# A change to a kernel

A Trainium2 kernel in raw Bass. Each change is traced through the code before it is run; then its result is given, and at the end why.

## The inputs

From the reference program:

~~~python
D_MODEL = 1024
BATCH = 1
SEQ = 2048
DEPTH = 1
CHUNK = 64
ROPE_THETA = 10000.0
EPS = 1e-6
NEG_INF = -1e30
ATT_HEAD_DIM = 64
ATT_WIDTH = D_MODEL // 2
ATT_HEADS = ATT_WIDTH // ATT_HEAD_DIM
ATT_KV_HEADS = ATT_HEADS // 4
ATT_GROUP = ATT_HEADS // ATT_KV_HEADS
KV_WIDTH = ATT_KV_HEADS * ATT_HEAD_DIM
WINDOW = 128
WINDOW_CHUNKS = WINDOW // CHUNK
WIN_KEYS = WINDOW_CHUNKS * CHUNK
HGRN_WIDTH = D_MODEL - ATT_WIDTH
HGRN_EXPAND = 128
HGRN_HEADS = HGRN_WIDTH // HGRN_EXPAND
HGRN_HEAD_K = HGRN_EXPAND
HGRN_HEAD_V = HGRN_WIDTH // HGRN_HEADS
D_MIX = ATT_WIDTH + HGRN_WIDTH
_IN_SIZES = (ATT_WIDTH, KV_WIDTH, KV_WIDTH, ATT_WIDTH,
             HGRN_WIDTH, HGRN_WIDTH, HGRN_WIDTH, HGRN_WIDTH)
P_IN = int(sum(_IN_SIZES))
SPLIT_POINTS = tuple(int(v) for v in np.cumsum(_IN_SIZES)[:-1])
kernel_name = "hybrid_swa_sink_hgrn2_block"
_drawn_inputs = setup_inputs
def setup_inputs(seed: int = 0) -> dict:
    key = jax.random.key(seed)
    ks = jax.random.split(key, 8)
    x = jax.random.normal(ks[0], (BATCH, SEQ, D_MODEL), jnp.float32)
    w_norm_pre = 1.0 + 0.01 * jax.random.normal(ks[1], (DEPTH, D_MODEL), jnp.float32)
    w_in = jax.random.normal(ks[2], (DEPTH, D_MODEL, P_IN), jnp.float32) * D_MODEL ** -0.5
    attn_sinks = 0.5 * jax.random.normal(ks[3], (DEPTH, ATT_HEADS), jnp.float32)
    hgrn_lb = 0.1 * jax.random.normal(ks[4], (DEPTH + 1, HGRN_WIDTH), jnp.float32)
    hgrn_norm = 1.0 + 0.01 * jax.random.normal(ks[5], (DEPTH, HGRN_HEAD_V), jnp.float32)
    w_out = jax.random.normal(ks[6], (DEPTH, D_MIX, D_MODEL), jnp.float32) * D_MIX ** -0.5
    w_norm_post = 1.0 + 0.01 * jax.random.normal(ks[7], (DEPTH, D_MODEL), jnp.float32)
    return {"x": x, "w_norm_pre": w_norm_pre, "w_in": w_in, "attn_sinks": attn_sinks,
            "hgrn_lb": hgrn_lb, "hgrn_norm": hgrn_norm, "w_out": w_out,
            "w_norm_post": w_norm_post}
def setup_inputs(seed=0):
    import zlib
    import numpy as np
    out = dict(_drawn_inputs(seed))
    spreads = {}
    factors = {'w_norm_pre': 3.397, 'attn_sinks': 64.0, 'hgrn_norm': 37.797, 'w_norm_post': 46.243}
    for name, (base, spread) in spreads.items():
        noise = np.random.default_rng([zlib.crc32(name.encode()), seed]).standard_normal(out[name].shape)
        drawn = base * np.exp(spread * noise) if base else spread * noise
        out[name] = __import__('jax').numpy.asarray(drawn.astype(out[name].dtype))
    for name, factor in factors.items():
        out[name] = (out[name] * factor).astype(out[name].dtype)
    return out
~~~

## The kernel

This version passes the check below. Parts that the changes do not touch are left out, as marked.

~~~python
import math
from contextlib import ExitStack
import numpy as np
import concourse.bass as bass
from concourse import mybir
FP32 = mybir.dt.float32
FP32R = mybir.dt.float32r
INT32 = mybir.dt.int32
ALU = mybir.AluOpType
ACT = mybir.ActivationFunctionType
AX = mybir.AxisListType
P = 128
SEQ, D_MODEL = 2048, 1024
N = 512
TILES = SEQ // N
KT = D_MODEL // P
CHUNK = 64
CHUNKS = N // CHUNK
PAIRS = N // P
HEADS = 4
QT = 4
# ... lines 22 to 25 left out
K_TILE, V_TILE = 0, 1
# ... lines 27 to 30 left out
ROPE_TILES = [K_TILE] + [Q0 + j for j in range(QT)]
# ... lines 32 to 36 left out
SCORES0 = Z0 + 3
PAIR0 = H0 + 3
# ... lines 39 to 41 left out
XSUM = 2
def forget(h):
    return H0 + 4 * h
def query(h):
    return H0 + 4 * h + 1
def value(h):
    return H0 + 4 * h + 2
def gate(h):
    return H0 + 4 * h + 3
# ... lines 51 to 60 left out
        self.sem, self.per_tile = sem, per_tile
    def start(self, engine):
        engine.sem_inc(self.sem, self.per_tile)
    def after(self, tile, i):
        assert -self.per_tile <= i < self.per_tile
        return tile * self.per_tile + (self.per_tile + i + 1)
def hybrid_block(nc, x, x_rows, weights, cos, sin, vectors, w_post, squares, out):
    ctx = ExitStack()
    with ctx:
        def sb(name, shape, dt=FP32):
            return ctx.enter_context(nc.sbuf_tensor(name, [P] + shape, dt))
# ... lines 72 to 75 left out
        mix_hi, mix_lo = sb("mix_hi", [KT, N], FP32R), sb("mix_lo", [KT, N], FP32R)
# ... lines 77 to 79 left out
        queries = q_gate[:, 0:QT, :].rearrange("p q n -> p (q n)").rearrange(
            "p (h c j n) -> p h c j n", h=2, c=CHUNKS, j=2)
        k_t = sb("k_t", [2, CHUNK + N])
        v_t = sb("v_t", [CHUNK + N])
# ... lines 84 to 104 stand in the diff
        first_mask = sb("first_mask", [P])
        w_post_t = sb("w_post_t", [2, N])
# ... lines 107 to 122 stand in the diff
        def acc(w):
            return bank[w % 3]
        y_bank = (score_b, bank[2], bank[0], bank[1]), (probs_b, att_b, tok_b, pair_b)
        x_first = [sem(f"x_first{k}") for k in range(0, KT, 2)]
# ... lines 127 to 131 left out
        def count(name, per_tile):
            return Count(sem(name), per_tile)
# ... lines 134 to 166 stand in the diff
        y_scaled, finished_pool = count("y_scaled", 2), count("finished_pool", 2)
# ... lines 168 to 171 left out
            engine.wait_ge(*loaded(w_loaded[RAW_SLOT[w]], RAW_USES[RAW_SLOT[w]], tile, w // RAW_SLOTS))
# ... lines 173 to 186 stand in the diff
        @block.sync
        def _(sp):
# ... lines 189 to 223 left out
            sp.wait_ge(stored[0], 32 * (TILES + 1))
# ... lines 225 to 236 stand in the diff
                stationary, moving = ((w_hi, h_hi), (w_lo, h_hi), (w_hi, h_lo))[part]
                mm = pe.matmul(acc(w)[:, :], stationary[:, s, k, :], moving[:, k, :],
# ... lines 239 to 241 left out
            def out_product(half, k, b, part):
                w = OUT0 + 4 * half + k // 2
                mix, weight = ((mix_hi, w_hi), (mix_lo, w_hi), (mix_hi, w_lo))[part]
                mm = pe.matmul(y_bank[half][b][:, :], mix[:, k, b * P:(b + 1) * P],
# ... lines 246 to 250 left out
            def scores(t, c):
# ... lines 252 to 256 left out
                for b in range(4):
                    g, hp = b // 2, b % 2
                    mm = pe.matmul(score_b[:, pair(b)], queries[:, hp, c, :, :].rearrange("p j n -> p (j n)"),
                                   k_t[:, g, chunk(c, 2)], start=True, stop=True)
                mm.then_inc(scored.sem, 1)
            def turn(t, c):
# ... lines 263 to 265 left out
                for b in range(4):
                    mm = pe.transpose(probs_b[:, pair(b)], probs[:, c % 2, b, :], ident)
                mm.then_inc(turned.sem, 1)
            def weigh(t, c):
                pe.wait_ge(p_turned.sem, p_turned.after(t, c))
                for g in range(2):
# ... lines 272 to 330 stand in the diff
                    if w < 3:
# ... lines 332 to 341 left out
                step = 3 * (KT - 1)
# ... lines 343 to 355 left out
                for b in range(4):
                    for part in range(3):
                        mm = out_product(0, KT - 1, b, part)
                for w in range(4):
                    pe.wait_ge(lo_split.sem, lo_split.after(t, OUT0 + 4 + w))
                    for b in range(4):
                        for k in (2 * w, 2 * w + 1):
                            for part in range(3):
                                mm = out_product(1, k, b, part)
                    if w < 3:
# ... lines 366 to 373 stand in the diff
            for i in range(2):
                act.dma_start(sq_in[:, i, :], squares[:, i * P:(i + 1) * P]).then_inc(stored[1], 16)
            links = [0]
            def then(tile, instruction):
                instruction.then_inc(act_step.sem, 1)
                act.wait_ge(act_step.sem, act_step.after(tile, links[0]))
                links[0] += 1
# ... lines 381 to 404 left out
            def rstd(tile, src, dst, width, bias=eps[:, :]):
                then(tile, act.activation(dst, src, ACT.Ln, scale=1.0 / width, bias=bias))
                return act.activation(dst, dst, ACT.Exp, scale=-0.5)
# ... lines 408 to 433 left out
            for h in range(2):
                act.dma_start(w_post_t[:, h, :], w_post[:, h * N:(h + 1) * N]).then_inc(stored[0], 16)
            act.wait_ge(dve_setup, 2)
# ... lines 437 to 455 stand in the diff
                        for w in split_at(s):
                            split_hi(t + w // WT, w % WT)
                    if s - 1 in ROPE_TILES:
                        r = ROPE_TILES.index(s - 1)
                        src, dst = ((f_a, f_b), (f_c, f_d))[r % 2]
# ... lines 461 to 466 left out
                    if kind == 0:
                        act.wait_ge(tile_read.sem, tile_read.after(t, forget(h)))
# ... lines 469 to 485 stand in the diff
                        gate_second(t, z)
                    if kind == 0:
                        act.wait_ge(f_arg.sem, f_arg.after(t, h))
# ... lines 489 to 498 stand in the diff
                        exp_scores(t, c)
# ... lines 500 to 509 stand in the diff
                    if s in XSQ:
# ... lines 511 to 520 left out
                for b, cols in ((0, (0, 1)), (1, (0, 1)), (2, (0, 1)), (3, (0,)), (3, (1,))):
# ... lines 522 to 525 left out
                    act.dma_start(out[bass.ds(t * N + b * P, P), cols[0] * N:(cols[-1] + 1) * N].rearrange("p (h n) -> p h n", n=N),
                                  q_gate[:, 2 * b + cols[0]:2 * b + cols[-1] + 1, :]).then_inc(stored[b // 2], 16)
# ... lines 528 to 534 stand in the diff
            def then(tile, instruction):
                instruction.then_inc(dve_step.sem, 1)
                dve.wait_ge(dve_step.sem, dve_step.after(tile, links[0]))
                links[0] += 1
            def low_h(tile, k):
# ... lines 540 to 548 stand in the diff
            dve.memset(v_t[:, 0:CHUNK], 0.0)
            dve.memset(a_t[:, :], 0.0)
# ... lines 551 to 584 left out
            def per_chunk(ap):
                return ap.rearrange("p (c n) -> p c n", n=CHUNK)
            def rope_copy(t, r):
# ... lines 588 to 594 stand in the diff
                a, b = ((f_a, f_b), (f_c, f_d))[r % 2]
# ... lines 596 to 602 left out
                if r == 0:
                    for g in range(2):
                        rows = slice(64 * g, 64 * g + 64)
                        last = dve.tensor_tensor(k_t[rows, g, CHUNK:], a[rows, :], b[rows, :], ALU.add)
                else:
                    dve.wait_ge(stored[0], t * 32 + 32)
                    last = dve.tensor_tensor(queries[:, (r - 1) // 2, :, (r - 1) % 2, :], per_chunk(a[:, :]),
                                             per_chunk(b[:, :]), ALU.add)
                last.then_inc(roped.sem, 1)
            def gate_scale(t, w, i):
                dve.wait_ge(tile_done.sem, tile_done.after(t, w))
                dve.wait_ge(gate_done.sem, gate_done.after(t, i - 1))
                dve.tensor_tensor(g_b[:, :], acc(w)[:, :], x_scale[:, :], ALU.mult).then_inc(tile_read.sem, 1)
            def gate_first(t, i):
                dve.wait_ge(gate_ln.sem, gate_ln.after(t, i))
# ... lines 618 to 631 stand in the diff
                dve.wait_ge(scored.sem, scored.after(t, c))
# ... lines 633 to 641 left out
            def softmax_sums(t, c):
                dve.wait_ge(p_exp.sem, p_exp.after(t, c))
                dve.wait_ge(p_normed.sem, p_normed.after(t, c - 1))
# ... lines 645 to 665 stand in the diff
                    if kind == 3:
# ... lines 667 to 673 stand in the diff
                        rope_copy(t, ROPE_TILES.index(s - 1))
                    if s - 1 == V_TILE:
                        dve.wait_ge(tile_done.sem, tile_done.after(t, V_TILE))
                        dve.wait_ge(x_rstd.sem, x_rstd.after(t, 0))
# ... lines 678 to 699 stand in the diff
                        rope_turn(t, ROPE_TILES.index(s - 2))
                    if 0 <= c < CHUNKS:
# ... lines 702 to 704 left out
                    if kind == 0:
                        dve.wait_ge(f_ln.sem, f_ln.after(t, h_of))
# ... lines 707 to 727 stand in the diff
                                                  ALU.mult, ALU.add))
# ... lines 729 to 736 stand in the diff
                        gates = q_gate[:, QT:, chunk(c - 1)]
                        dve.wait_ge(weighed.sem, weighed.after(t, c - 1))
                        if c == 1:
                            dve.wait_ge(gate_done.sem, gate_done.after(t, QT - 1))
                        dve.tensor_tensor(gates, att_b[:, 0:2 * P].rearrange("p (j n) -> p j n", j=QT), gates,
                                          ALU.mult).then_inc(gated.sem, 1)
                        if c == CHUNKS:
                            dve.tensor_copy(k_t[:, :, 0:CHUNK], k_t[:, :, N:])
# ... lines 745 to 751 stand in the diff
                        dve.tensor_scalar(y_bias[:, :], y_sq[:, 0:4], 1.0 / D_MODEL, EPS, ALU.mult, ALU.add).then_inc(y_biased.sem, 1)
                for b in range(4):
# ... lines 754 to 758 left out
                    for half in range(b in Y_POOL, 2):
                        y = q_gate[:, 2 * b + half, :]
                        dve.scalar_tensor_tensor(y, y, y_scale[:, b:b + 1], x_in[:, 2 * b + half, :], ALU.mult, ALU.add).then_inc(finished.sem, 1)
# ... lines 762 to 768 stand in the diff
                pool.wait_ge(hi_split.sem, hi_split.after(tile, w))
                s = SPLIT_SLOT[w]
                pool.tensor_tensor(w_lo[:, s, :, :], w_raw[:, RAW_SLOT[w], :, :], w_hi[:, s, :, :], ALU.subtract).then_inc(lo_split.sem, 1)
# ... lines 772 to 781 left out
            for i in range(1, FIRST_POOL):
# ... lines 783 to 785 left out
                pool.tensor_tensor(x_sq[:, :], x_sq[:, :] if i > 1 else q_gate[:, FIRST_SQUARES[0], :],
# ... lines 787 to 821 stand in the diff
                    y = q_gate[:, 2 * b, :]
                    pool.wait_ge(y_rstd.sem, y_rstd.after(t, b))
                    pool.tensor_tensor(y, y, y_scale[:, b:b + 1].broadcast_to([P, N]), ALU.mult).then_inc(y_scaled.sem, 1)
                    pool.wait_ge(y_scaled.sem, y_scaled.after(t, b // 2))
                    pool.tensor_tensor(y, y, x_in[:, 2 * b, :], ALU.add).then_inc(finished_pool.sem, 1)
def weight_tiles(w_in, w_out):
    head = lambda start, j: slice(start + 64 * j, start + 64 * j + 64)
    starts = np.cumsum([0, 512, 128, 128, 512, 512, 512, 512])
    q_a, k_a, v_a, z_a, q_r, f_r, i_r, z_r = (int(v) for v in starts)
# ... lines 831 to 871 left out
~~~

## The check

Each version is built for the chip and then run in the instruction-level simulator with its race detector on. The run must end, and the outputs must be finite and agree with the reference within bounds. A version can fail by a data race, a semaphore race, a deadlock, NaN or inf, wrong values, a read of memory that it has not written, or a refusal by the build. The simulator fills memory that was never written with NaN and refuses most reads of bytes that still belong to an earlier tile.

## Change 1, to the kernel above

~~~diff
--- before.py
+++ after.py
@@ -84,21 +84,19 @@
         cos_t, sin_t = sb("cos_t", [N]), sb("sin_t", [N])
         f_a, f_b, f_c, f_d = (sb(f"f_{c}", [N]) for c in "abcd")
         g_a, g_b = sb("g_a", [N]), sb("g_b", [N])
-        q_dec = sb("q_dec", [PAIRS, 3, CHUNK])
-        k_end = sb("k_end", [PAIRS, 3, CHUNK])
-        k_dec = sb("k_dec", [N])
+        q_mid, k_mid = sb("q_mid", [N]), sb("k_mid", [N])
         v_r, z_r, h_mix = sb("v_r", [N]), sb("z_r", [N]), sb("h_mix", [N])
         probs = sb("probs", [2, 4, P])
         probs_t = sb("probs_t", [N])
         v_tok = sb("v_tok", [P])
-        kv_tok = sb("kv_tok", [2, P])
-        a_t = sb("a_t", [P])
-        o_tok = sb("o_tok", [P])
+        kv_tok = sb("kv_tok", [2, N])
+        a_t = sb("a_t", [N])
         carry = sb("carry", [HEADS, P])
-        ring = sb("ring", [2, P])
+        read_state = sb("read_state", [PAIRS, P])
         x_sq, x_acc, x_scale = sb("x_sq", [N]), sb("x_acc", [N]), sb("x_scale", [N])
         reset = sb("reset", [N])
-        ones = sb("ones", [P])
+        ones_r = sb("ones_r", [P], FP32R)
+        ones = ones_r[:, :].bitcast(FP32)
         sq_in = sb("sq_in", [2, P])
         ident = sq_in[:, 0, :]
         causal = sq_in[:, 1, :].bitcast(INT32)
@@ -107,16 +105,20 @@
         vec = sb("vec", [KT + 1 + 2 * HEADS + 4])
         w_pre, w_head = vec[:, 0:KT], vec[:, KT:KT + 1]
         lb_in, sink_in = vec[:, KT + 1:KT + 1 + 2 * HEADS], vec[:, KT + 1 + 2 * HEADS:]
-        lb, lb_rest = sb("lb", [HEADS]), sb("lb_rest", [HEADS])
-        lb_e = sb("lb_e", [2 * HEADS])
-        lb_m = sb("lb_m", [HEADS])
+        bounds = sb("bounds", [5 * HEADS])
+        lb, lb_rest = bounds[:, 0:HEADS], bounds[:, HEADS:2 * HEADS]
+        lb_e, lb_m = bounds[:, 2 * HEADS:4 * HEADS], bounds[:, 4 * HEADS:]
         sink8 = sb("sink8", [4])
-        g_last = sb("g_last", [CHUNKS])
-        decay, pair_decay = sb("decay", [2, CHUNKS]), sb("pair_decay", [2, PAIRS])
-        top, s_max, s_sum, s_inv = (sb(n, [4]) for n in ("top", "s_max", "s_sum", "s_inv"))
-        sink_d = sb("sink_d", [4])
-        o_sq = sb("o_sq", [1])
-        y_sq, y_bias, y_scale = sb("y_sq", [8]), sb("y_bias", [4]), sb("y_scale", [4])
+        g_mid = sb("g_mid", [PAIRS])
+        to_mid, to_end = sb("to_mid", [2, PAIRS]), sb("to_end", [2, PAIRS])
+        to_next = sb("to_next", [PAIRS - 1])
+        s_stats = sb("s_stats", [5, 4])
+        top, s_max, s_sum, s_inv, sink_d = (s_stats[:, i, :] for i in range(5))
+        o_sq, o_scale = v_r, v_r
+        o_sq_hi, o_sq_lo = mix_hi[:, KT - 1, :], mix_lo[:, KT - 1, :]
+        pair_state = h_mix[:, :].rearrange("p (q n) -> p q n", q=PAIRS)
+        y_stats = sb("y_stats", [16])
+        y_sq, y_bias, y_scale = y_stats[:, 0:8], y_stats[:, 8:12], y_stats[:, 12:16]
         eps = sb("eps", [1])
         bank = [ctx.enter_context(nc.psum_tensor(f"bank{i}", [P, N], FP32)) for i in range(8)]
         score_b, probs_b, att_b, tok_b, pair_b = bank[3:]
@@ -134,33 +136,32 @@
         tile_done = count("tile_done", WT - 2)
         x_summed, y_done = count("x_summed", 1), count("y_done", 8)
         scored, turned, weighed = (count(n, CHUNKS) for n in ("scored", "turned", "weighed"))
-        G = HEADS * PAIRS
-        to_tok, a_u, o_done, o_turned = (count(n, G) for n in ("to_tok", "a_u", "o_done", "o_turned"))
+        k_turned, v_turned, a_done, u_done = (count(n, HEADS) for n in ("k_turned", "v_turned", "a_done", "u_done"))
+        o_done, o_summed = count("o_done", HEADS), count("o_summed", HEADS)
         hi_split = count("hi_split", WT)
         gate_ln, gate_sig = (count(n, QT + HEADS) for n in ("gate_ln", "gate_sig"))
-        f_ln, f_sig, f_log, f_exp, f_end = (count(n, HEADS) for n in ("f_ln", "f_sig", "f_log", "f_exp", "f_end"))
+        f_ln, f_sig, f_log, f_exp = (count(n, HEADS) for n in ("f_ln", "f_sig", "f_log", "f_exp"))
         p_exp, p_turned = count("p_exp", CHUNKS), count("p_turned", CHUNKS)
-        kv_ready, o_normed = count("kv_ready", G), count("o_normed", G)
+        k_ready, v_ready, o_squared, o_rstd = (count(n, HEADS) for n in ("k_ready", "v_ready", "o_squared", "o_rstd"))
         mixa_hi, mixh_hi = count("mixa_hi", QT), count("mixh_hi", HEADS)
         x_squared, h_hi_done = count("x_squared", KT), count("h_hi_done", KT)
         y_squared, x_rstd, y_rstd = count("y_squared", 8), count("x_rstd", 1), count("y_rstd", 4)
-        act_step = count("act_step", 2 * (QT + HEADS) + 2 * HEADS + 3 * HEADS * PAIRS + 1 + 4)
+        act_step = count("act_step", 2 * (QT + HEADS) + 2 * HEADS + HEADS + 1 + 4)
         tile_read = count("tile_read", OUT0)
         roped = count("roped", len(ROPE_TILES))
         gate_arg = count("gate_arg", QT + HEADS)
-        f_gate, f_scan, f_rel = (count(n, HEADS) for n in ("f_gate", "f_scan", "f_rel"))
-        a_masked, state_done, mixed = (count(n, G) for n in ("a_masked", "state_done", "mixed"))
-        head_mixed = count("head_mixed", HEADS)
+        f_gate, f_scan = count("f_gate", HEADS), count("f_scan", HEADS)
+        a_masked, state_done, o_gated, head_mixed = (count(n, HEADS) for n in ("a_masked", "state_done", "o_gated", "head_mixed"))
         m_sub, p_inv, gated = (count(n, CHUNKS) for n in ("m_sub", "p_inv", "gated"))
         h_lo_done = count("h_lo_done", KT)
         gate_done = count("gate_done", QT + HEADS)
         f_arg, f_d_scaled = count("f_arg", HEADS), count("f_d_scaled", HEADS)
         y_read, y_biased, finished = count("y_read", 8), count("y_biased", 1), count("finished", 8 - len(Y_POOL))
-        dve_step = count("dve_step", 1 + len(ROPE_TILES) + CHUNKS * 4 + 1 + HEADS * 2)
+        dve_step = count("dve_step", 1 + len(ROPE_TILES) + CHUNKS * 4 + 1 + HEADS * 8)
         dve_setup, lb_step = sem("dve_setup"), sem("lb_step")
         act_setup, sum_step, vec_loaded = sem("act_setup"), sem("sum_step"), sem("vec_loaded")
         lo_split = count("lo_split", WT)
-        k_dec_done, k_chunk_end, k_end_done = (count(n, HEADS) for n in ("k_dec_done", "k_chunk_end", "k_end_done"))
+        k_mid_done, o_low = count("k_mid_done", HEADS), count("o_low", HEADS)
         p_normed = count("p_normed", CHUNKS)
         mixa_lo, mixh_lo = count("mixa_lo", QT), count("mixh_lo", HEADS)
         x_added = count("x_added", KT - 1)
@@ -173,14 +174,7 @@
         def chunk(c, n=1):
             return slice(c * CHUNK, (c + n) * CHUNK)
         def by_pair(ap):
-            return ap.rearrange("p (q c n) -> p q c n", q=PAIRS, c=2)
-        def decays(h, i):
-            d = decay[:, h % 2, :].rearrange("p (q c) -> p q c", c=2)[:, :, i]
-            return d.unsqueeze(2).broadcast_to([P, PAIRS, CHUNK])
-        def states(g):
-            h, p = divmod(g, PAIRS)
-            return (carry[:, h, :] if p == 0 else ring[:, (p - 1) % 2, :],
-                    carry[:, h, :] if p == PAIRS - 1 else ring[:, p % 2, :])
+            return ap.rearrange("p (q n) -> p q n", q=PAIRS)
         def pair(p):
             return slice(p * P, (p + 1) * P)
         block = ctx.enter_context(nc.Block())
@@ -225,12 +219,12 @@
             sp.wait_ge(stored[1], 48 * TILES + 32)
         @block.tensor
         def _(pe):
-            for c in (tile_done, x_summed, y_done, scored, turned, weighed, to_tok, a_u, o_done, o_turned):
+            for c in (tile_done, x_summed, y_done, scored, turned, weighed, k_turned, v_turned, a_done, u_done, o_done, o_summed):
                 c.start(pe)
             def sum_x(tile):
                 pe.wait_ge(y_read.sem, y_read.after(tile, -4))
                 pe.wait_ge(x_added.sem, x_added.after(tile, KT - 2))
-                pe.matmul(probs_b[:, :], ones[:, :], x_acc[:, :], start=True, stop=True).then_inc(x_summed.sem, 1)
+                pe.matmul(probs_b[:, :], ones, x_acc[:, :], start=True, stop=True).then_inc(x_summed.sem, 1)
             def products(w, m, last):
                 k, part = m // 3, m % 3
                 s = SPLIT_SLOT[w]
@@ -272,59 +266,64 @@
                     mm = pe.matmul(att_b[64 * g:64 * g + 64, 0:2 * P], v_tok[:, 64 * g:64 * g + 64],
                                    probs_t[:, 2 * P * g:2 * P * (g + 1)], start=True, stop=True)
                 mm.then_inc(weighed.sem, 1)
-            def pair_to_tok(t, g):
-                h, p = divmod(g, PAIRS)
-                if p == 0:
-                    pe.wait_ge(k_end_done.sem, k_end_done.after(t, h))
-                    pe.wait_ge(tile_read.sem, tile_read.after(t, value(h)))
-                pe.transpose(tok_b[:, 0:P], k_end[:, p, 1:3, :].rearrange("p c n -> p (c n)"), ident)
-                pe.transpose(tok_b[:, P:2 * P], v_r[:, pair(p)], ident).then_inc(to_tok.sem, 1)
-            def pair_products(t, g):
-                h, p = divmod(g, PAIRS)
-                if p == 0:
-                    pe.wait_ge(k_dec_done.sem, k_dec_done.after(t, h))
-                pe.wait_ge(mixed.sem, mixed.after(t, g - 1))
-                pe.wait_ge(kv_ready.sem, kv_ready.after(t, g))
-                pe.matmul(pair_b[:, 0:P].rearrange("p (c n) -> p c n", c=2), k_dec[:, pair(p)], q_dec[:, p, 0::2, :],
-                          start=True, stop=True)
-                pe.matmul(pair_b[0:CHUNK, CHUNK:P], k_end[:, p, 0, :], q_dec[:, p, 2, :], start=True, stop=True)
-                pe.matmul(pair_b[:, P:2 * P], kv_tok[:, 0, :], kv_tok[:, 1, :], start=True, stop=True).then_inc(a_u.sem, 1)
-            def pair_out(t, g):
-                o = tok_b[:, 2 * P:3 * P]
-                pe.wait_ge(a_masked.sem, a_masked.after(t, g))
-                pe.matmul(o, a_t[:, :], kv_tok[:, 1, :], start=True, stop=False, skip_group_check=True)
-                pe.matmul(o, q_dec[:, g % PAIRS, 0:2, :].rearrange("p c n -> p (c n)"), states(g)[0],
-                          start=False, stop=True, skip_group_check=True).then_inc(o_done.sem, 1)
-            def pair_turn(t, g):
-                pe.wait_ge(state_done.sem, state_done.after(t, g))
-                pe.wait_ge(o_normed.sem, o_normed.after(t, g))
-                pe.transpose(pair_b[:, 3 * P:4 * P], o_tok[:, :], ident).then_inc(o_turned.sem, 1)
+            def head_turn(t, h):
+                pe.wait_ge(k_mid_done.sem, k_mid_done.after(t, h))
+                pe.wait_ge(o_rstd.sem, o_rstd.after(t, h - 1))
+                for p in range(PAIRS):
+                    mm = pe.transpose(tok_b[:, pair(p)], k_mid[:, pair(p)], ident)
+                mm.then_inc(k_turned.sem, 1)
+                pe.wait_ge(tile_read.sem, tile_read.after(t, value(h)))
+                pe.wait_ge(o_gated.sem, o_gated.after(t, h - 1))
+                for p in range(PAIRS):
+                    mm = pe.transpose(pair_b[:, pair(p)], v_r[:, pair(p)], ident)
+                mm.then_inc(v_turned.sem, 1)
+            def head_products(t, h):
+                pe.wait_ge(v_ready.sem, v_ready.after(t, h))
+                for p in range(PAIRS):
+                    mm = pe.matmul(pair_b[:, pair(p)], k_mid[:, pair(p)], q_mid[:, pair(p)], start=True, stop=True)
+                mm.then_inc(a_done.sem, 1)
+                pe.wait_ge(k_ready.sem, k_ready.after(t, h))
+                for p in range(PAIRS):
+                    mm = pe.matmul(tok_b[:, pair(p)], kv_tok[:, 0, pair(p)], kv_tok[:, 1, pair(p)], start=True, stop=True)
+                mm.then_inc(u_done.sem, 1)
+            def head_out(t, h):
+                pe.wait_ge(a_masked.sem, a_masked.after(t, h))
+                pe.wait_ge(state_done.sem, state_done.after(t, h))
+                for p in range(PAIRS):
+                    pe.matmul(pair_b[:, pair(p)], kv_tok[:, 1, pair(p)], a_t[:, pair(p)],
+                              start=True, stop=False, skip_group_check=True)
+                    mm = pe.matmul(pair_b[:, pair(p)], read_state[:, p, :], q_mid[:, pair(p)],
+                                   start=False, stop=True, skip_group_check=True)
+                mm.then_inc(o_done.sem, 1)
+            def head_sum(t, h):
+                pe.wait_ge(o_low.sem, o_low.after(t, h))
+                pe.matmul(tok_b[:, :], ones_r[:, :], o_sq_hi, start=True, stop=False, skip_group_check=True)
+                pe.matmul(tok_b[:, :], ones_r[:, :], o_sq_lo, start=False, stop=True,
+                          skip_group_check=True).then_inc(o_summed.sem, 1)
             def between(t, w, m):
-                g = w - PAIR0
                 c = w - SCORES0
-                if m == 0 and 1 <= g <= G:
-                    pair_out(t, g - 1)
                 if m == 0 and w == XSUM:
                     pe.wait_ge(stored[1], 32)
+                    sum_x(t)
                 if m == 4:
                     if 0 <= c < CHUNKS:
                         scores(t, c)
                     if 1 <= c <= CHUNKS:
                         turn(t, c - 1)
-                if m == 8:
-                    if 1 <= g <= G:
-                        pair_turn(t, g - 1)
-                    if 0 <= g < G:
-                        pair_to_tok(t, g)
+                for h in range(HEADS):
+                    if w == gate(h) and m == 9:
+                        head_turn(t, h)
+                    if w == gate(h) and m == 21:
+                        head_products(t, h)
+                    if w == gate(h) + 1 and m == 9:
+                        head_out(t, h)
+                    if w == gate(h) + 2 and m == 9:
+                        head_sum(t, h)
                 if m == 12 and 1 <= c <= CHUNKS:
                     weigh(t, c - 1)
-                if m == 0 and w == XSUM:
-                    sum_x(t)
-                if m == 16 and 0 <= g < G:
-                    pair_products(t, g)
             pe.wait_ge(dve_setup, 1)
             for i in range(4):
-                pe.matmul(tok_b[:, :], ones[:, :], reset[:, :], start=True, stop=True)
+                pe.matmul(tok_b[:, :], ones, reset[:, :], start=True, stop=True)
             with pe.Fori(0, TILES) as t:
                 for w in range(OUT0):
                     pe.wait_ge(lo_split.sem, lo_split.after(t, w))
@@ -366,8 +365,8 @@
                         mm.then_inc(tile_done.sem, 1)
         @block.scalar
         def _(act):
-            for c in (hi_split, gate_ln, gate_sig, f_ln, f_sig, f_log, f_exp, f_end, p_exp, p_turned, kv_ready,
-                      o_normed, mixa_hi, mixh_hi, x_squared, h_hi_done, y_squared, x_rstd, y_rstd, act_step):
+            for c in (hi_split, gate_ln, gate_sig, f_ln, f_sig, f_log, f_exp, p_exp, p_turned, k_ready, v_ready,
+                      o_squared, o_rstd, mixa_hi, mixh_hi, x_squared, h_hi_done, y_squared, x_rstd, y_rstd, act_step):
                 c.start(act)
             act.dma_start(vec[:, :], vectors).then_inc(vec_loaded, 16)
             act.preload_act_table_set("natural_log_exp_and_others")
@@ -437,19 +436,20 @@
             act.activation(lb_e[:, :], lb_e[:, :], ACT.Exp).then_inc(act_setup, 1)
             with act.Fori(0, TILES) as t:
                 for s in range(WT):
-                    g, c = s - PAIR0, s - SCORES0
+                    c = s - SCORES0
                     h, kind = divmod(s - 1 - H0, 4) if H0 < s <= OUT0 else (0, None)
                     z = s - 1 - Z0 if 0 <= s - 1 - Z0 < QT else None
                     if s == XSUM:
                         act.wait_ge(x_summed.sem, x_summed.after(t, 0))
                         rstd(t, probs_b[:, :], x_scale[:, :], D_MODEL).then_inc(x_rstd.sem, 1)
-                    if 1 <= g <= G:
-                        o = tok_b[:, 2 * P:3 * P]
-                        act.wait_ge(o_done.sem, o_done.after(t, g - 1))
-                        act.wait_ge(o_turned.sem, o_turned.after(t, g - 2))
-                        then(t, act.activation(o_tok[:, :], o, ACT.Square, accum_out=o_sq[:, :]))
-                        then(t, rstd(t, o_sq[:, :], o_sq[:, :], P))
-                        act.activation(o_tok[:, :], o, ACT.Copy, scale=o_sq[:, :]).then_inc(o_normed.sem, 1)
+                    for head in range(HEADS):
+                        if s == gate(head) + 2:
+                            act.wait_ge(o_done.sem, o_done.after(t, head))
+                            act.activation(o_sq_hi, pair_b[:, :], ACT.Square)
+                            act.activation(o_sq[:, :], pair_b[:, :], ACT.Square).then_inc(o_squared.sem, 1)
+                        if s == gate(head) + 3:
+                            act.wait_ge(o_summed.sem, o_summed.after(t, head))
+                            rstd(t, tok_b[:, :], o_scale[:, :], P).then_inc(o_rstd.sem, 1)
                     for k in H_PARTS.get(s, ()):
                         round_h(t + 1, k)
                     if s == K_TILE + 1:
@@ -469,17 +469,21 @@
                         log1p_exp(t, f_b[:, :], f_a[:, :]).then_inc(f_ln.sem, 1)
                     if kind == 1:
                         act.wait_ge(f_scan.sem, f_scan.after(t, h))
-                        act.activation(f_d[:, :], f_c[:, :], ACT.Exp)
-                        act.activation(f_b[:, :], f_c[:, :], ACT.Exp, scale=-1.0).then_inc(f_exp.sem, 1)
+                        act.activation(f_b[:, :], f_c[:, :], ACT.Exp, scale=-1.0)
+                        act.activation(to_mid[:, h % 2, :], g_mid[:, :], ACT.Exp)
+                        act.activation(to_end[:, h % 2, :], by_pair(f_c[:, :])[:, :, P - 1], ACT.Exp)
+                        act.activation(f_d[:, :], f_c[:, :], ACT.Exp).then_inc(f_exp.sem, 1)
                     if kind == 3:
                         gate_first(t, QT + h)
                     if 1 <= c <= CHUNKS:
                         act.wait_ge(turned.sem, turned.after(t, c - 1))
                         act.activation(v_tok[:, :], att_b[:, 2 * P:3 * P], ACT.Copy)
                         act.activation(probs_t[:, :], probs_b[:, :], ACT.Copy).then_inc(p_turned.sem, 1)
-                    if 0 <= g < G:
-                        act.wait_ge(to_tok.sem, to_tok.after(t, g))
-                        act.activation(kv_tok[:, :, :], tok_b[:, 0:2 * P], ACT.Copy).then_inc(kv_ready.sem, 1)
+                    if kind == 2:
+                        act.wait_ge(k_turned.sem, k_turned.after(t, h))
+                        act.activation(kv_tok[:, 0, :], tok_b[:, :], ACT.Copy).then_inc(k_ready.sem, 1)
+                        act.wait_ge(v_turned.sem, v_turned.after(t, h))
+                        act.activation(kv_tok[:, 1, :], pair_b[:, :], ACT.Copy).then_inc(v_ready.sem, 1)
                     if 0 <= c < 3:
                         exp_scores(t, c)
                     if z is not None:
@@ -489,10 +493,10 @@
                         act.activation(f_a[:, :], f_a[:, :], ACT.Exp).then_inc(f_sig.sem, 1)
                     if kind == 3:
                         gate_second(t, QT + h)
-                    if 1 <= g <= G and g % PAIRS == 0:
-                        head = g // PAIRS - 1
-                        act.wait_ge(head_mixed.sem, head_mixed.after(t, head))
-                        act.activation(mix_hi[:, QT + head, :], h_mix[:, :], ACT.Copy).then_inc(mixh_hi.sem, 1)
+                    for head in range(HEADS):
+                        if s == gate(head) + 3:
+                            act.wait_ge(head_mixed.sem, head_mixed.after(t, head))
+                            act.activation(mix_hi[:, QT + head, :], h_mix[:, :], ACT.Copy).then_inc(mixh_hi.sem, 1)
                     for w in split_at(s) if s != K_TILE + 1 else ():
                         split_hi(t + w // WT, w % WT)
                     if 3 <= c < CHUNKS:
@@ -500,10 +504,6 @@
                     if kind == 0:
                         act.wait_ge(f_gate.sem, f_gate.after(t, h))
                         act.activation(f_b[:, :], f_b[:, :], ACT.Ln).then_inc(f_log.sem, 1)
-                    if kind == 1:
-                        act.wait_ge(f_rel.sem, f_rel.after(t, h))
-                        act.activation(decay[:, h % 2, :], g_last[:, :], ACT.Exp)
-                        act.activation(f_c[:, :], f_c[:, :], ACT.Exp).then_inc(f_end.sem, 1)
                     for j in MIXA.get(s, ()):
                         act.wait_ge(gated.sem, gated.after(t, CHUNKS - 1))
                         act.activation(mix_hi[:, j, :], q_gate[:, QT + j, :], ACT.Copy).then_inc(mixa_hi.sem, 1)
@@ -528,7 +528,7 @@
             assert links[0] == act_step.per_tile, links[0]
         @block.vector
         def _(dve):
-            for c in (tile_read, roped, gate_arg, f_gate, f_scan, f_rel, a_masked, state_done, mixed,
+            for c in (tile_read, roped, gate_arg, f_gate, f_scan, a_masked, state_done, o_gated,
                       head_mixed, m_sub, p_inv, gated, gate_done, f_arg, f_d_scaled, h_lo_done, y_read, y_biased, finished, dve_step):
                 c.start(dve)
             links = [0]
@@ -540,9 +540,9 @@
                 dve.wait_ge(h_hi_done.sem, h_hi_done.after(tile, k))
                 dve.scalar_tensor_tensor(h_lo[:, k, :], x_in[:, k, :], w_pre[:, k:k + 1], h_hi[:, k, :],
                                          ALU.mult, ALU.subtract).then_inc(h_lo_done.sem, 1)
-            dve.memset(ones[:, :], 1.0)
-            dve.memset(reset[:, :].rearrange("p (c n) -> p c n", n=CHUNK)[:, :, 1:CHUNK], 1.0)
-            dve.memset(reset[:, :].rearrange("p (c n) -> p c n", n=CHUNK)[:, :, 0:1], 0.0).then_inc(dve_setup, 1)
+            dve.memset(ones, 1.0)
+            dve.memset(by_pair(reset[:, :])[:, :, 1:P], 1.0)
+            dve.memset(by_pair(reset[:, :])[:, :, 0:1], 0.0).then_inc(dve_setup, 1)
             dve.memset(eps[:, :], EPS)
             dve.memset(carry[:, :, :], 0.0)
             dve.memset(k_t[:, :, :], 0.0)
@@ -588,7 +588,7 @@
                 w = ROPE_TILES[r]
                 src = (f_a, f_c)[r % 2]
                 dve.wait_ge(tile_done.sem, tile_done.after(t, w))
-                dve.wait_ge(k_dec_done.sem, k_dec_done.after(t, -1))
+                dve.wait_ge(k_mid_done.sem, k_mid_done.after(t, -1))
                 dve.wait_ge(roped.sem, roped.after(t, r - 2))
                 dve.tensor_copy(src[:, :], acc(w)[:, :]).then_inc(tile_read.sem, 1)
             def rope_turn(t, r):
@@ -618,14 +618,37 @@
                 dve.scalar_tensor_tensor(g_a[:, :], g_b[:, :], 0.0, g_a[:, :], ALU.min, ALU.subtract).then_inc(gate_arg.sem, 1)
             def gate_second(t, i, dst):
                 dve.wait_ge(gate_sig.sem, gate_sig.after(t, i))
-                dve.tensor_tensor(dst, g_b[:, :], g_a[:, :], ALU.mult).then_inc(gate_done.sem, 1)
-            def carry_state(t, g):
-                h, p = divmod(g, PAIRS)
-                state, after = states(g)
-                dve.wait_ge(a_u.sem, a_u.after(t, g))
-                dve.scalar_tensor_tensor(after, state, pair_decay[:, h % 2, p:p + 1], pair_b[:, P:2 * P],
-                                         ALU.mult, ALU.add).then_inc(state_done.sem, 1)
-                dve.copy_predicated(a_t[:, :], causal, pair_b[:, 0:P]).then_inc(a_masked.sem, 1)
+                if i < QT:
+                    dve.tensor_tensor(dst, g_b[:, :], g_a[:, :], ALU.mult).then_inc(gate_done.sem, 1)
+                else:
+                    dve.scalar_tensor_tensor(dst, g_b[:, :], w_head, g_a[:, :], ALU.mult, ALU.mult).then_inc(gate_done.sem, 1)
+            def mask_head(t, h):
+                dve.wait_ge(a_done.sem, a_done.after(t, h))
+                dve.tensor_scalar(read_state[:, 0, :], carry[:, h, :], to_mid[:, h % 2, 0:1], None, ALU.mult)
+                dve.copy_predicated(by_pair(a_t[:, :]), causal.unsqueeze(1).broadcast_to([P, PAIRS, P]),
+                                    by_pair(pair_b[:, :])).then_inc(a_masked.sem, 1)
+            def carry_head(t, h):
+                start = to_mid[:, h % 2, 0:1]
+                dve.wait_ge(mixh_lo.sem, mixh_lo.after(t, h - 1))
+                dve.wait_ge(u_done.sem, u_done.after(t, h))
+                then(t, dve.scalar_tensor_tensor(pair_state[:, 0, :], carry[:, h, :], start, tok_b[:, pair(0)], ALU.mult, ALU.add))
+                for p in range(1, PAIRS):
+                    step = to_next[:, p - 1:p]
+                    follows = dve.scalar_tensor_tensor(pair_state[:, p, :], pair_state[:, p - 1, :], step, tok_b[:, pair(p)],
+                                                       ALU.mult, ALU.add)
+                    last = dve.tensor_scalar(read_state[:, p, :], pair_state[:, p - 1, :], step, None, ALU.mult)
+                    if p == PAIRS - 1:
+                        last.then_inc(state_done.sem, 1)
+                    then(t, follows)
+                dve.tensor_scalar(carry[:, h, :], pair_state[:, PAIRS - 1, :], to_end[:, h % 2, PAIRS - 1:], None, ALU.mult)
+            def gate_head(t, h):
+                dve.wait_ge(gate_done.sem, gate_done.after(t, QT + h))
+                dve.wait_ge(o_squared.sem, o_squared.after(t, h))
+                dve.tensor_tensor(h_mix[:, :], pair_b[:, :], z_r[:, :], ALU.mult).then_inc(o_gated.sem, 1)
+            def mix_head(t, h):
+                dve.wait_ge(o_rstd.sem, o_rstd.after(t, h))
+                dve.wait_ge(o_gated.sem, o_gated.after(t, h))
+                dve.tensor_tensor(h_mix[:, :], h_mix[:, :], o_scale[:, :], ALU.mult).then_inc(head_mixed.sem, 1)
             def softmax_first(t, c):
                 pr = probs[:, c % 2, :, :]
                 src = score_b[:, :].rearrange("p (b m) -> p b m", b=4)
@@ -645,21 +668,12 @@
                 then(t, dve.reduce_sum(s_sum[:, :], probs[:, c % 2, :, :], axis=AX.X))
                 then(t, dve.tensor_tensor(s_sum[:, :], s_sum[:, :], sink_d[:, :], ALU.add))
                 dve.reciprocal(s_inv[:, :], s_sum[:, :]).then_inc(p_inv.sem, 1)
-            def mix_pair(t, g):
-                h, p = divmod(g, PAIRS)
-                dve.wait_ge(o_turned.sem, o_turned.after(t, g))
-                if p == 0:
-                    dve.wait_ge(mixh_lo.sem, mixh_lo.after(t, h - 1))
-                dve.tensor_scalar(h_mix[:, pair(p)], pair_b[:, 3 * P:4 * P], w_head, None, ALU.mult).then_inc(mixed.sem, 1)
-                if p == PAIRS - 1:
-                    dve.wait_ge(mixed.sem, mixed.after(t, g))
-                    dve.tensor_tensor(h_mix[:, :], h_mix[:, :], z_r[:, :], ALU.mult).then_inc(head_mixed.sem, 1)
             def copy_y(t, half, b):
                 dve.wait_ge(y_squared.sem, y_squared.after(t, 4 * half + b))
                 dve.tensor_tensor(q_gate[:, 2 * b + half, :], y_bank[half][b][:, :], w_post_t[:, half, :], ALU.mult).then_inc(y_read.sem, 1)
             with dve.Fori(0, TILES) as t:
                 for s in range(WT):
-                    g, c = s - PAIR0, s - SCORES0
+                    c = s - SCORES0
                     h_of, kind = divmod(s - 1 - H0, 4) if H0 < s <= OUT0 else (0, None)
                     if 0 <= s - 1 - Z0 < QT:
                         gate_scale(t, s - 1, s - 1 - Z0)
@@ -667,7 +681,7 @@
                         gate_scale(t, gate(h_of), QT + h_of)
                     if kind == 0:
                         dve.wait_ge(tile_done.sem, tile_done.after(t, forget(h_of)))
-                        dve.wait_ge(k_dec_done.sem, k_dec_done.after(t, h_of - 1))
+                        dve.wait_ge(k_mid_done.sem, k_mid_done.after(t, h_of - 1))
                         dve.wait_ge(roped.sem, roped.after(t, QT))
                         dve.tensor_tensor(f_b[:, :], acc(forget(h_of))[:, :], x_scale[:, :], ALU.mult).then_inc(tile_read.sem, 1)
                     if s - 1 in ROPE_TILES:
@@ -678,22 +692,23 @@
                         dve.tensor_tensor(v_t[:, CHUNK:], acc(V_TILE)[:, :], x_scale[:, :], ALU.mult).then_inc(tile_read.sem, 1)
                     if kind == 2:
                         dve.wait_ge(tile_done.sem, tile_done.after(t, query(h_of)))
-                        dve.wait_ge(o_done.sem, o_done.after(t, PAIRS * h_of - 1))
+                        dve.wait_ge(o_done.sem, o_done.after(t, h_of - 1))
                         dve.wait_ge(f_d_scaled.sem, f_d_scaled.after(t, h_of))
-                        dve.tensor_tensor(q_dec[:, :, 0::2, :], by_pair(acc(query(h_of))[:, :]), by_pair(f_d[:, :]),
-                                          ALU.mult).then_inc(tile_read.sem, 1)
+                        dve.tensor_tensor(q_mid[:, :], acc(query(h_of))[:, :], f_d[:, :], ALU.mult).then_inc(tile_read.sem, 1)
                         dve.wait_ge(tile_done.sem, tile_done.after(t, value(h_of)))
                         dve.tensor_tensor(v_r[:, :], acc(value(h_of))[:, :], x_scale[:, :], ALU.mult).then_inc(tile_read.sem, 1)
-                        dve.wait_ge(f_end.sem, f_end.after(t, h_of))
-                        d = decay[:, h_of % 2, :].rearrange("p (q c) -> p q c", c=2)
-                        dve.tensor_tensor(pair_decay[:, h_of % 2, :], d[:, :, 0], d[:, :, 1], ALU.mult)
-                        dve.wait_ge(tile_read.sem, tile_read.after(t, query(h_of)))
-                        dve.tensor_tensor(q_dec[:, :, 1, :], q_dec[:, :, 2, :], decays(h_of, 0), ALU.mult)
-                    if 1 <= g <= G and c >= CHUNKS:
-                        mix_pair(t, g - 1)
-                    if g == G:
-                        dve.wait_ge(mixh_hi.sem, mixh_hi.after(t, HEADS - 1))
-                        dve.tensor_tensor(mix_lo[:, KT - 1, :], h_mix[:, :], mix_hi[:, KT - 1, :], ALU.subtract).then_inc(mixh_lo.sem, 1)
+                        then(t, dve.tensor_tensor(to_next[:, :], to_end[:, h_of % 2, 0:PAIRS - 1], to_mid[:, h_of % 2, 1:], ALU.mult))
+                    for h in range(HEADS):
+                        if s == gate(h) + 1:
+                            mask_head(t, h)
+                            carry_head(t, h)
+                        if s == gate(h) + 2:
+                            gate_head(t, h)
+                        if s == gate(h) + 3:
+                            mix_head(t, h)
+                            if h == HEADS - 1:
+                                dve.wait_ge(mixh_hi.sem, mixh_hi.after(t, h))
+                                dve.tensor_tensor(mix_lo[:, KT - 1, :], h_mix[:, :], mix_hi[:, KT - 1, :], ALU.subtract).then_inc(mixh_lo.sem, 1)
                     for k in H_PARTS.get(s, ()):
                         low_h(t + 1, k)
                     if s - 2 in ROPE_TILES:
@@ -707,21 +722,14 @@
                         dve.scalar_tensor_tensor(f_a[:, :], f_b[:, :], 0.0, f_a[:, :], ALU.min, ALU.subtract).then_inc(f_arg.sem, 1)
                     if kind == 1:
                         dve.wait_ge(f_exp.sem, f_exp.after(t, h_of))
-                        then(t, dve.tensor_copy(g_last[:, :], per_chunk(f_c[:, :])[:, :, CHUNK - 1]))
-                        dve.tensor_tensor(per_chunk(f_c[:, :]), g_last[:, :].unsqueeze(2).broadcast_to([P, CHUNKS, CHUNK]),
-                                          per_chunk(f_c[:, :]), ALU.subtract).then_inc(f_rel.sem, 1)
                         dve.tensor_tensor(f_d[:, :], f_d[:, :], x_scale[:, :], ALU.mult).then_inc(f_d_scaled.sem, 1)
                     if kind == 3:
                         gate_first(t, QT + h_of)
-                    if 1 <= g <= G and c < CHUNKS:
-                        mix_pair(t, g - 1)
                     if 0 <= c < 3:
                         softmax_sums(t, c)
                     if 0 <= s - 1 - Z0 < QT:
                         dve.wait_ge(stored[1], t * 48 + 32)
                         gate_second(t, s - 1 - Z0, q_gate[:, s - 1 - Z0 + QT, :])
-                    if 0 <= g < G and kind == 0:
-                        carry_state(t, g)
                     if kind == 0:
                         dve.wait_ge(f_sig.sem, f_sig.after(t, h_of))
                         then(t, dve.tensor_scalar(f_b[:, :], f_a[:, :], lb_rest[:, h_of:h_of + 1], lb[:, h_of:h_of + 1],
@@ -729,8 +737,6 @@
                         dve.tensor_scalar(f_a[:, :], f_b[:, :], -1.0, 1.0, ALU.mult, ALU.add).then_inc(f_gate.sem, 1)
                     if kind == 3:
                         gate_second(t, QT + h_of, z_r[:, :])
-                    if 0 <= g < G and kind != 0:
-                        carry_state(t, g)
                     if 3 <= c < CHUNKS:
                         softmax_sums(t, c)
                     if 1 <= c <= CHUNKS:
@@ -745,7 +751,10 @@
                             dve.tensor_copy(v_t[:, 0:CHUNK], v_t[:, N:])
                     if kind == 0:
                         dve.wait_ge(f_log.sem, f_log.after(t, h_of))
-                        dve.tensor_tensor_scan(f_c[:, :], reset[:, :], f_b[:, :], 0.0, ALU.mult, ALU.add).then_inc(f_scan.sem, 1)
+                        then(t, dve.tensor_tensor_scan(f_c[:, :], reset[:, :], f_b[:, :], 0.0, ALU.mult, ALU.add))
+                        then(t, dve.tensor_copy(g_mid[:, :], by_pair(f_c[:, :])[:, :, CHUNK - 1]))
+                        dve.tensor_tensor(by_pair(f_c[:, :]), by_pair(f_c[:, :]), g_mid[:, :].unsqueeze(2).broadcast_to([P, PAIRS, P]),
+                                          ALU.subtract).then_inc(f_scan.sem, 1)
                     if s == OUT0 + 4:
                         for b in range(4):
                             copy_y(t, 0, b)
@@ -762,7 +771,7 @@
             assert links[0] == dve_step.per_tile, links[0]
         @block.gpsimd
         def _(pool):
-            for c in (lo_split, k_dec_done, k_chunk_end, k_end_done, p_normed, mixa_lo, mixh_lo, x_added,
+            for c in (lo_split, k_mid_done, o_low, p_normed, mixa_lo, mixh_lo, x_added,
                       y_scaled, finished_pool):
                 c.start(pool)
             def split_lo(tile, w):
@@ -787,35 +796,31 @@
                                    q_gate[:, FIRST_SQUARES[i], :], ALU.add).then_inc(pool_sum, 1)
             with pool.Fori(0, TILES) as t:
                 for s in range(WT):
-                    g, c = s - PAIR0, s - SCORES0
+                    c = s - SCORES0
                     h_of, kind = divmod(s - 1 - H0, 4) if H0 < s <= OUT0 else (0, None)
-                    if kind == 2:
-                        pool.wait_ge(f_exp.sem, f_exp.after(t, h_of))
-                        pool.wait_ge(a_u.sem, a_u.after(t, PAIRS * h_of - 1))
-                        pool.tensor_tensor(k_dec[:, :], f_a[:, :], f_b[:, :], ALU.mult).then_inc(k_dec_done.sem, 1)
                     if s - 1 in XSQ[1:]:
                         add_x(t + 1, XSQ.index(s - 1))
                     for j in MIXA.get(s - 1, ()):
                         pool.wait_ge(mixa_hi.sem, mixa_hi.after(t, j))
                         pool.tensor_tensor(mix_lo[:, j, :], q_gate[:, QT + j, :], mix_hi[:, j, :], ALU.subtract).then_inc(mixa_lo.sem, 1)
-                    if 1 <= g < G and g % PAIRS == 0:
-                        h = g // PAIRS - 1
-                        pool.wait_ge(mixh_hi.sem, mixh_hi.after(t, h))
-                        pool.tensor_tensor(mix_lo[:, QT + h, :], h_mix[:, :], mix_hi[:, QT + h, :],
-                                           ALU.subtract).then_inc(mixh_lo.sem, 1)
+                    for h in range(HEADS):
+                        if s == gate(h) + 2:
+                            pool.wait_ge(o_squared.sem, o_squared.after(t, h))
+                            pool.tensor_tensor(o_sq_lo, o_sq[:, :], o_sq_hi, ALU.subtract).then_inc(o_low.sem, 1)
+                        if s == gate(h) + 4 and h < HEADS - 1:
+                            pool.wait_ge(mixh_hi.sem, mixh_hi.after(t, h))
+                            pool.tensor_tensor(mix_lo[:, QT + h, :], h_mix[:, :], mix_hi[:, QT + h, :],
+                                               ALU.subtract).then_inc(mixh_lo.sem, 1)
                     if 0 <= c < 3:
                         norm_probs(t, c)
                     for w in split_at(s):
                         split_lo(t + w // WT, w % WT)
                     if kind == 1:
-                        pool.wait_ge(f_end.sem, f_end.after(t, h_of))
-                        pool.wait_ge(a_u.sem, a_u.after(t, PAIRS * h_of - 1))
-                        pool.tensor_tensor(k_end[:, :, 0::2, :], by_pair(f_a[:, :]), by_pair(f_c[:, :]), ALU.mult).then_inc(k_chunk_end.sem, 1)
+                        pool.wait_ge(f_exp.sem, f_exp.after(t, h_of))
+                        pool.wait_ge(a_done.sem, a_done.after(t, h_of - 1))
+                        pool.tensor_tensor(k_mid[:, :], f_a[:, :], f_b[:, :], ALU.mult).then_inc(k_mid_done.sem, 1)
                     if 3 <= c < CHUNKS:
                         norm_probs(t, c)
-                    if kind == 1:
-                        pool.wait_ge(k_chunk_end.sem, k_chunk_end.after(t, h_of))
-                        pool.tensor_tensor(k_end[:, :, 1, :], k_end[:, :, 0, :], decays(h_of, 1), ALU.mult).then_inc(k_end_done.sem, 1)
                 pool.wait_ge(y_read.sem, y_read.after(t, 3))
                 pool.wait_ge(res_loaded, t * 32 + 32)
                 for b in Y_POOL:
~~~

### Trace

1. The hunks in order.
 - Buffers: `q_dec`, `k_end`, `k_dec`, `o_tok`, `ring` go. `q_mid`, `k_mid`, a wider `kv_tok` and `a_t`, and `read_state` come. `ones` becomes an FP32 view of `ones_r`.
 - Small buffers are merged. `o_sq`, `o_scale` alias `v_r`; `o_sq_hi/lo` alias row KT-1 of `mix_hi/mix_lo`; `pair_state` aliases `h_mix`.
 - Counts change from 16 per tile to 4; `act_step` and `dve_step` get new totals. `by_pair` views four runs of 128.
 - PE: `head_turn`, `head_products`, `head_out`, `head_sum` on `tok_b` and `pair_b`; `between` uses m = 9 and 21.
 - Scalar engine: squares, rstd, the exponentials, the `kv_tok` copies.
 - Vector engine: `reset`, `w_head` folded into `z_r`, `mask_head`, `carry_head`, `gate_head`, `mix_head`, the scan by pairs.
 - Pool: `k_mid`, `o_sq_lo`, `mixh_lo`.

2. Space. Removed: 3072+3072+2048+1024+512+512+1024 = 11264 bytes per partition. Added: 2048+2048+4096+2048+2048 = 12288. Growth is about 1 KiB, less some small buffers. The full total is not printed; small growth, skipped.

3. Algebra. `reset` is zero at each pair's first token, so `f_c` is the log decay within 128 tokens. `g_mid` takes index 63, then `f_c` has it subtracted. `k_mid` carries exp(-f_c), `q_mid` exp(f_c), so their product has the decay from s to t. `pair_state[0] = carry*to_mid + U0`, and `to_next = to_end[p-1]*to_mid[p]` moves it to the next midpoint. `read_state[p]` is the old state in that frame, and `carry` takes `to_end[3]`. Shapes: A is [s,t], U is [dk,dv], output is [dv,t]. The recurrence is the same.

4. Does a masked entry overflow? The setup takes exp of two rows near zero into `lb_e`; if `lb` is their softmax (setup lines left out), it is near 0.5 and log f is at least about -0.75. `w_norm_pre` near 3.4 saturates the gate; a typical log is about -0.33, so 64 steps give about -21, with extremes near -32. A masked product near e^64 times a modest q is below 3e38. `copy_predicated` drops it, and `a_t` was zeroed over all N by the memset.

5. Step totals. Vector, per head: the `f_b` affine 1, scan 1, `g_mid` 1, `to_next` 1, `carry_head` 1+3. That is 8, matching `HEADS * 8`. Scalar, per head: the Ln inside `rstd`, 1, matching `+ HEADS`. The closing asserts on `links[0]` hold.

6. `pair_b`, head 0. PE transposes v after `tile_read.after(t, value(h))`; the scalar engine copies it and raises `v_ready`; only then does PE write A. `mask_head` reads A after `a_done`, and `head_out` waits `a_masked`. The scalar squares follow `o_done`; `gate_head` waits `o_squared`, so two engines do not share the bank. The next head's transposes wait `o_gated.after(t, h - 1)`. Closed.

7. `head_out` puts four groups in one bank, each with `start=True`. The Trainium skill (PSUM page) says this clears the bits of the whole bank. Pair 0 has both matmuls issued before pair 1 starts, and no earlier pair accumulates again, so its data stay. The two `head_sum` matmuls are likewise adjacent. Closed.

8. `tok_b`. Transposed k is copied under `k_turned`, U waits `k_ready`, `carry_head` waits `u_done`. `head_sum` rewrites the bank after `o_low`, which follows `o_squared`, `o_done`, and so `state_done`. That increment sits on the p=3 `read_state` write, issued after the last read of `tok_b`; the PSUM page calls the vector queue strict FIFO, and the `then` waits cover p=0 to 2. Could the p=3 `follows` still be running? It is one place earlier on the same datapath, and the vector engine page has the next instruction start after the pipe empties. The next head's k transposes wait `o_rstd(h-1)`.

9. `v_r` as `o_sq` and `o_scale`. The scalar engine writes it after `o_done(h)`, past PE's transposes. Pool reads it for `o_low`; `rstd` overwrites it after `o_summed`, which waits `o_low`. `mix_head` reads it at s = gate(h)+3 and the vector engine overwrites it at gate(h)+4. Closed: `o_rstd` orders the scalar write before that read, and the overwrite waits the next head's `f_d_scaled`, raised on the vector engine after `mix_head`.

10. Row KT-1 as scratch. For t=1, head 0, the previous tile's output products come earlier on PE, and the scalar write waits `o_done`. For head 3 the true `mix_hi` row is written after `head_mixed`, hence after `o_rstd` and `o_summed`, when PE has read the squares. `mix_lo` row 7 follows `mixh_hi`. Closed.

11. `h_mix` as `pair_state`. `carry_head(h)` waits `mixh_lo.after(t, h - 1)`; pool raises it at s = gate(h), after the scalar copy at gate(h)-1. Head 0 waits for the previous tile's fourth increment, by the vector engine itself. In `carry_head` every `pair_state[p-1]` read follows a `then`. `gate_head` overwrites later.

12. `read_state` and `a_t` are rewritten after `a_done(h)`, which PE issues after `head_out(h-1)`. `q_mid` waits `o_done(h-1)`. `k_mid` waits `a_done(h-1)`. `to_mid` and `to_end` alternate on h%2, and the scalar write for h+2 waits `f_scan(h+2)`. `g_mid` for h+1 is written after the vector wait on `f_exp(h)`, which rides on the last exponential. `f_b` reuse waits `k_mid_done`.

13. Deadlock, with H0=10 (inferred from K, V, four Q, four Z). PE at w=13, m=9 waits `k_mid_done(0)` from pool at s=12 and `tile_read(12)` from the vector engine at s=13. The scalar engine at s=13 waits `turned(3)`, PE m=4, then copies. PE at m=21 gets both. At w=14, m=9 it needs `state_done`, done early in vector s=14 after tile 13. At w=15, m=9 it needs `o_low` from pool s=15. Rstd is at s=16. No cycle. Head 3: w=26 and 27 lie in the output phase, whose `between` call is left out; the removed blocks used m=0, 8 and 16 there up to w=29, and m=9 lies within `step` = 21.

14. Last tile end: half 1 writes `tok_b` and `pair_b`. Their last readers precede `mixh_lo(3)`, which the k=7 products need; that wait is in left-out lines. The next tile's first `tok_b` write follows `f_scan`, later on the vector queue than the copies of y.

15. Operands. Pool touches only SBUF. Each vector instruction has one PSUM input. `copy_predicated` takes a 3-D mask with step 0. `ones_r` is written through an FP32 view and read as FP32R; 1.0 is exact in either, and whether the builder objects to that view the Trainium skill does not say. `w_head` is per partition, and the output now has dv on partitions, so the fold is right.

16. Weighing. No fault was found in the printed lines. The riskiest new access is the squares in row KT-1 of `mix_hi`, closed by `act.wait_ge(o_done.sem, ...)` and by `o_summed` before head 3's real write. The residue is the FP32R view and left-out space. The forecast is a pass.

Verdict before the run: it passes the check (chance of passing: 82 in 100).

### Result

The version passed the check.

## Why change 1 passed

A near version failed with a data race:

~~~text
PsumBankConflict: PSUM bank conflict (core 0): DVE READ(bank7) and the earlier Activation READ(bank7) both use PSUM bank 7, partitions 0-31, and nothing orders them: the earlier instruction is Activation instruction #115 and engine DVE is only synchronized with Activation instructions through #113.
Prior Instruction I-1987 : ACT Activation out=[dt.float32@v_r_set:[[512, 128], [1, 512]]] in=[dt.float32@bank7_set:[[512, 128], [1, 512]], 0, 1, 0] func=ActivationFunctionType.Square  update:S[o_squared]++1
[cut]
~~~

From that version to this one:

~~~diff
--- before.py
+++ after.py
@@ -625,4 +625,5 @@
             def mask_head(t, h):
                 dve.wait_ge(a_done.sem, a_done.after(t, h))
+                dve.tensor_scalar(read_state[:, 0, :], carry[:, h, :], to_mid[:, h % 2, 0:1], None, ALU.mult)
                 dve.copy_predicated(by_pair(a_t[:, :]), causal.unsqueeze(1).broadcast_to([P, PAIRS, P]),
                                     by_pair(pair_b[:, :])).then_inc(a_masked.sem, 1)
@@ -630,5 +631,4 @@
                 start = to_mid[:, h % 2, 0:1]
                 dve.wait_ge(mixh_lo.sem, mixh_lo.after(t, h - 1))
-                dve.tensor_scalar(read_state[:, 0, :], carry[:, h, :], start, None, ALU.mult)
                 dve.wait_ge(u_done.sem, u_done.after(t, h))
                 then(t, dve.scalar_tensor_tensor(pair_state[:, 0, :], carry[:, h, :], start, tok_b[:, pair(0)], ALU.mult, ALU.add))
@@ -643,5 +643,6 @@
                 dve.tensor_scalar(carry[:, h, :], pair_state[:, PAIRS - 1, :], to_end[:, h % 2, PAIRS - 1:], None, ALU.mult)
             def gate_head(t, h):
-                dve.wait_ge(o_done.sem, o_done.after(t, h))
+                dve.wait_ge(gate_done.sem, gate_done.after(t, QT + h))
+                dve.wait_ge(o_squared.sem, o_squared.after(t, h))
                 dve.tensor_tensor(h_mix[:, :], pair_b[:, :], z_r[:, :], ALU.mult).then_inc(o_gated.sem, 1)
             def mix_head(t, h):
~~~

The place most easily broken is `pair_b` after `head_out`. `score_b, probs_b, att_b, tok_b, pair_b = bank[3:]` makes it bank 7. The scalar engine squares it twice, and `gate_head` multiplies it by `z_r` on the vector engine. Both follow `o_done`.

In the near version `gate_head` waited only `o_done.after(t, h)`, which releases both engines at once. Its message has a DVE read of bank 7 unordered against an Activation `Square` from bank 7 into `v_r` with `update:S[o_squared]++1`: the second square. The DVE instruction is cut off. `mask_head` of the next head also reads bank 7, but behind `a_done` and so behind `v_ready`, which is later on the scalar queue, and `copy_y` waits `y_squared`. That leaves the multiply in `gate_head`.

Here `dve.wait_ge(o_squared.sem, o_squared.after(t, h))` orders that pair. The increment is on the later square, and the scalar queue is strict FIFO. `o_squared` also implies `o_done`, so dropping that wait loses nothing.

The deciding rule is in the message and in the Trainium skill's PSUM page: two engines may not access one bank and quadrant together, reads against reads included. The same hunk adds the `gate_done` wait, so `z_r` is complete before this same-engine read. The next head's write of the bank waits `o_gated`.

The trace in hindsight. The forecast was right. Step 6 decided it: "`gate_head` waits `o_squared`, so two engines do not share the bank".

Step 8 is false in "has the next instruction start after the pipe empties": the vector page adds that an instruction not held starts earlier. So in the printed waits the p=3 `follows` is covered for `head_sum` only by in-order completion on the vector engine. The scalar engine's `gate_second`, which is left out, may also order it through `gate_arg`, raised after the `then` on that `follows`. The simulator accepts it; the chip is not run.

Step 13 is false in "m=0, 8 and 16 there up to w=29": the m=16 block needs g < G, so it ends at w=28.

Step 4 is too tight in "log f is at least about -0.75": the two rows of `hgrn_lb` have spread 0.1 over 512 columns, so, if `lb` is their softmax, some columns have `lb` near 0.40 and a floor near -0.9.

Step 4 also rested on guessed gate values, step 13 on an inferred H0 and unseen calls, step 14 on left-out waits. The pass settles the build doubts, the FP32R view and space. No step checked the `z_r` read, which `gate_done` covers.

To carry over. When a change lets a second engine read a PSUM bank that another engine is reading, check that the later reader waits on the first reader's last access, not only on the matmul that filled the bank.
